# A change to a kernel

A Trainium2 kernel in Tile. Each change is traced through the code before it is run; then its result is given, and at the end why.

## The inputs

From the reference program:

~~~python
D_MODEL = 1024
BATCH = 1
SEQ = 1024
DEPTH = 1
ROPE_THETA = 10000.0
RMS_EPS = 1e-6
NEG_INF = -1e30
MLA_HEADS = 8
MLA_Q_RANK = 256
MLA_KV_RANK = 128
MLA_NOPE_DIM = 64
MLA_ROPE_DIM = 32
MLA_V_DIM = 64
MLA_QK_DIM = MLA_NOPE_DIM + MLA_ROPE_DIM
MLA_WIDTH = MLA_HEADS * MLA_V_DIM
Q_BLOCK = 128
DIL_CONFIGS = ((128, 1), (512, 4), (2048, 16))
DIL_GROUPS = len(DIL_CONFIGS)
DIL_HEADS_PER_GROUP = 8
DIL_HEAD_DIM = 64
DIL_HEADS = DIL_GROUPS * DIL_HEADS_PER_GROUP
DIL_QKV_WIDTH = DIL_HEADS * DIL_HEAD_DIM
DIL_WIDTH = DIL_HEADS_PER_GROUP * DIL_HEAD_DIM
IN_SPLITS = (MLA_Q_RANK, MLA_KV_RANK, MLA_ROPE_DIM, MLA_WIDTH,
             DIL_QKV_WIDTH, DIL_QKV_WIDTH, DIL_QKV_WIDTH, DIL_WIDTH,
             D_MODEL, D_MODEL)
IN_WIDTH = sum(IN_SPLITS)
kernel_name = "hybrid_mla_dilated_gated_encoder"
_drawn_inputs = setup_inputs
def setup_inputs(seed: int = 0) -> dict:
    key = jax.random.key(seed)
    ks = jax.random.split(key, 14)
    f32 = jnp.float32
    def normal(k, shape, fan_in):
        return jax.random.normal(k, shape, f32) * fan_in ** -0.5
    def gain(k, shape):
        return 1.0 + 0.02 * jax.random.normal(k, shape, f32)
    x = jax.random.normal(ks[0], (BATCH, SEQ, D_MODEL), f32)
    positions = jnp.broadcast_to(jnp.arange(SEQ, dtype=jnp.int32)[None, :], (BATCH, SEQ))
    return {
        "x": x,
        "positions": positions,
        "attn_norm_g": gain(ks[1], (DEPTH, D_MODEL)),
        "w_in": normal(ks[2], (DEPTH, D_MODEL, IN_WIDTH), D_MODEL),
        "b_gate": 0.02 * jax.random.normal(ks[3], (DEPTH, 2 * D_MODEL), f32),
        "mla_q_norm_g": gain(ks[4], (DEPTH, MLA_Q_RANK)),
        "mla_kv_norm_g": gain(ks[5], (DEPTH, MLA_KV_RANK)),
        "w_uq": normal(ks[6], (DEPTH, MLA_Q_RANK, MLA_HEADS * MLA_QK_DIM), MLA_Q_RANK),
        "w_ukv": normal(ks[7], (DEPTH, MLA_KV_RANK, MLA_HEADS * (MLA_NOPE_DIM + MLA_V_DIM)), MLA_KV_RANK),
        "w_o_mla": normal(ks[8], (DEPTH, MLA_WIDTH, D_MODEL), MLA_WIDTH),
        "w_o_dil": normal(ks[9], (DEPTH, DIL_WIDTH, D_MODEL), DIL_WIDTH),
        "w_out": normal(ks[10], (DEPTH, D_MODEL, D_MODEL), D_MODEL),
        "final_norm_g": gain(ks[11], (D_MODEL,)),
    }
def setup_inputs(seed=0):
    import zlib
    import numpy as np
    out = dict(_drawn_inputs(seed))
    spreads = {}
    factors = {'attn_norm_g': 8.0,
     'b_gate': 21.74,
     'mla_q_norm_g': 8.0,
     'mla_kv_norm_g': 8.0,
     'final_norm_g': 8.012}
    for name, (base, spread) in spreads.items():
        noise = np.random.default_rng([zlib.crc32(name.encode()), seed]).standard_normal(out[name].shape)
        drawn = base * np.exp(spread * noise) if base else spread * noise
        out[name] = __import__('jax').numpy.asarray(drawn.astype(out[name].dtype))
    for name, factor in factors.items():
        out[name] = (out[name] * factor).astype(out[name].dtype)
    return out
~~~

## The kernel

This version passes the check below. Parts that the changes do not touch are left out, as marked.

~~~python
from contextlib import ExitStack
import numpy as np
import concourse.bacc as bacc
import concourse.bass as bass
import concourse.tile as tile
from concourse import mybir
from concourse.bass_utils import run_bass_kernel_spmd
F32 = mybir.dt.float32
F32R = mybir.dt.float32r
I32 = mybir.dt.int32
AF = mybir.ActivationFunctionType
ALU = mybir.AluOpType
AX = mybir.AxisListType
PSUM = bass.MemoryType.PSUM
DRAM = bass.MemoryType.DRAM
S = 1024
D = 1024
EPS = 1e-6
NEG = -8e30
MAGIC = 12582912.0
INV_2PI = 0.15915493667125702
C_2PI = (6.28125, 0.0019350051879882812, 3.019915981956753e-07, 2.5579538487363607e-12)
PI_LO = 3.1415925
# ... lines 24 to 37 stand in the diff
            next(gen)
        except StopIteration as e:
            return e.value
class Net:
    def __init__(self, tc, a):
        self.tc, self.nc, self.a = tc, tc.nc, a
        self.owed = 0.0
    def feed(self, n):
        self.owed += n
        while self.owed >= 1:
            self.owed -= 1
            if self.manual:
                next(self.fill, None)
                continue
            with self.tc.issue_after(self.anchor.ins):
                next(self.fill, None)
    def dma(self, out, in_):
        out, in_ = (x.bitcast(F32) if x.dtype == F32R else x for x in (out, in_))
        self.nc.sync.dma_start(out=out, in_=in_)
    def mm3(self, out, lh, ll, rh, rl, start, stop, skip=False):
        mm = self.nc.tensor.matmul
        mm(out, lh, rh, start=start, stop=False, skip_group_check=skip)
        mm(out, lh, rl, start=False, stop=False, skip_group_check=skip)
        return mm(out, ll, rh, start=False, stop=stop, skip_group_check=skip)
    def split(self, raw, h, l, sub):
        self.nc.scalar.copy(out=h, in_=raw)
        sub.tensor_tensor(out=l, in0=raw, in1=h.bitcast(F32), op=ALU.subtract)
    def wload(self, src):
        raw = self.wp.tile([128, 8, 128], F32, name="w_raw")
        self.dma(raw, src)
        return raw
    def wtile(self, src, wp=None, n=8, bufs=4, raw=None):
        if raw is None:
            raw = self.wp.tile([128, 8, 128], F32, name="w_raw")
            self.dma(raw[:, :n], src)
        wp = wp or self.wp
        w = []
        for k in range(0, n, 4):
            m = min(4, n - k)
            h = wp.tile([128, 4, 128], F32R, name="w_h", bufs=bufs)
            l = wp.tile([128, 4, 128], F32R, name="w_l", bufs=bufs)
            self.split(raw[:, k:k + m], h[:, :m], l[:, :m], self.nc.gpsimd)
            w.append((h, l))
        return w
    def at(self, w, i):
        return tuple(x[:, i % 4] for x in w[i // 4])
    def proj_steps(self, w, half, pool):
        ps = pool.tile([128, 512], F32, name="pj")
        t = slice(half * 512, half * 512 + 512)
        for kc in range(8):
            self.mm3(ps, *self.at(w, kc), self.hTh[:, kc, t], self.hTl[:, kc, t], kc == 0, kc == 7)
            if kc < 7:
                yield
        return ps
    def constants(self, cp):
        nc, a = self.nc, self.a
        t = cp.tile([128, 1], F32, name="warm")
        nc.vector.memset(t, 0.0)
# ... lines 96 to 98 left out
        self.ident, self.ga, self.gq, self.hb, self.iv = c[:, 0:128], c[:, 128:136], c[:, 136:139], c[:, 139:155], c[:64, 155:156]
    def rsqrt(self, x, scale, pool, n):
# ... lines 101 to 103 left out
        v.tensor_scalar(out=x, in0=x, scalar1=scale, scalar2=EPS, op0=ALU.mult, op1=ALU.add)
# ... lines 105 to 111 left out
    def rsqrt_half(self, x, pool):
        v = self.nc.vector
        y, u = (pool.tile([128, 1], F32, name=f"rs_{c}") for c in "yu")
        self.nc.scalar.activation(out=y, in_=x, func=AF.Sqrt, scale=2.0)
# ... lines 116 to 127 left out
    def latent_proj(self, lp, wl, xp, pj):
# ... lines 129 to 135 left out
        for half in range(2):
            ps = [pj.tile([128, 512], F32, name="pj") for _ in range(4)]
            todo = []
            for kc in range(8):
# ... lines 140 to 144 left out
                for t in range(4):
                    todo.append((kc, t))
# ... lines 147 to 158 left out
            if half == 0:
                v.tensor_scalar(out=self.hb, in0=self.hb, scalar1=0.5, scalar2=None, op0=ALU.mult)
    def token_factors(self, xp, pp):
# ... lines 162 to 169 left out
        pt = pp.tile([128, 512], F32, name="pj")
# ... lines 171 to 175 left out
        self.dma(self.R, flat.partition_broadcast(128))
# ... lines 177 to 201 left out
    def rope(self, pa, pb, cos, sin, tp):
        nc = self.nc
        v = nc.vector
        m = [tp.tile([128, 512], F32, name=f"rope_m{i}") for i in range(4)]
# ... lines 206 to 226 left out
        for half in range(2):
# ... lines 228 to 253 left out
            m = tp.tile([64, 512], F32, name="rope_m0")
# ... lines 255 to 296 left out
    def dil_v(self, g, quad, tp, pj):
        nc, a = self.nc, self.a
        w = []
        for kk in range(2):
            raw = self.wp.tile([128, 4, 256], F32, name="w_raw")
            self.dma(raw, a["wv"][g * 2 + quad, kk])
            for k in range(0, 4, 2):
# ... lines 304 to 307 left out
                w.append((h, l))
        for t in range(8):
# ... lines 310 to 316 left out
            if g < 2:
# ... lines 318 to 320 left out
                x = slice(quad * 512, quad * 512 + 512)
# ... lines 322 to 326 left out
            else:
                st = tp.tile([128, 4, 64], F32, name="dv_s2")
                nc.scalar.mul(st, pv, f)
                self.dma(self.dv[2][128 * t:128 * t + 128, quad * 256:quad * 256 + 256], st.rearrange("p h d -> p (h d)"))
# ... lines 331 to 336 left out
            y = {}
            for i in range(2):
                for k in range(2):
                    x = y[i, k] = tp.tile([128, 512], F32, name=f"y{i}{k}", bufs=2)
                    c = kc + 4 * k
                    self.dma(x, a["xt"][i, :, c])
                    nc.scalar.mul(x, x, self.ga[:, c:c + 1])
            p.tensor_tensor(out=y[1, 1], in0=y[1, 0], in1=y[1, 1], op=ALU.add)
            p.tensor_tensor(out=y[1, 0], in0=y[0, 0], in1=y[1, 0], op=ALU.subtract)
            p.tensor_tensor(out=y[0, 0], in0=y[1, 1], in1=y[0, 0], op=ALU.subtract)
            p.tensor_tensor(out=y[0, 1], in0=y[0, 1], in1=y[0, 0], op=ALU.subtract)
            for i, x in enumerate((y[1, 1], y[0, 0], y[1, 0], y[0, 1])):
                self.split(x, self.sh[i][:, kc], self.sl[i][:, kc], nc.vector)
    def block_loads(self, n, item):
        raw = [self.raw_pools[n % 2].tile([128, 8, 128], F32, name="w_raw", bufs=2) for _ in range(2)]
        for i in range(2):
            self.dma(raw[i], self.a["wt"][item[0] + i])
        self.blk[n] = {(k, i): raw[i][:, 4 * k:4 * k + 4] for k in range(2) for i in range(2)}
    def block_minus(self, j, items):
        n, k = divmod(j, 7)
        if n < len(items) and k in (2, 3, 4, 6):
            b = self.blk[n]
            out, x, y = {2: ((0, 0), (0, 1), (0, 0)), 3: ((0, 1), (1, 1), (0, 1)), 4: ((0, 0), (1, 1), (0, 0)), 6: ((1, 0), (1, 0), (0, 0))}[k]
            self.nc.gpsimd.tensor_tensor(out=b[out], in0=b[x], in1=b[y], op=ALU.subtract)
    def block_operand(self, j, items):
        n, k = divmod(j, 7)
        if n < len(items):
            wp = (self.wp, self.wpx)[j % 2]
            h = wp.tile([128, 4, 128], F32R, name="w_h", bufs=4)
            l = wp.tile([128, 4, 128], F32R, name="w_l", bufs=4)
            self.split(self.blk[n][((0, 0), (1, 0), (0, 0), (0, 1), (0, 0), (1, 1), (1, 0))[k]], h, l, self.nc.gpsimd)
            self.opd[j] = h, l
    def block_product(self, j, ps):
        k = j % 7
        hx = lambda i, c: tuple(x[:, 4 * c:4 * c + 4, 512 * i:512 * i + 512] for x in (self.hTh, self.hTl))
        act = (lambda: hx(0, 0), lambda: hx(0, 1), lambda: self.s[0], lambda: self.s[2], lambda: self.s[1], lambda: self.s[3], lambda: hx(1, 1))[k]()
        w = self.opd.pop(j)
        out = ps["abcdacd"[k]]
        for kc in range(4):
            self.mm3(out, w[0][:, kc], w[1][:, kc], act[0][:, kc], act[1][:, kc], k < 4 and kc == 0, k in (1, 4, 5, 6) and kc == 3, skip=True)
    def block_steps(self, n, item, ps, tp):
        nc = self.nc
        v, act = nc.vector, nc.scalar
        a, b, c, d = (ps[x] for x in "abcd")
        tmp = {}
        def copied(i, x):
            tmp[i] = tp.tile([128, 512], F32, name="st_c", bufs=2)
            act.copy(out=tmp[i], in_=x)
        def both():
            tmp["t"] = tp.tile([128, 512], F32, name="st_t")
            v.tensor_tensor(out=tmp["t"], in0=d, in1=tmp[1], op=ALU.add)
        add = lambda x, i: v.tensor_tensor(out=x, in0=x, in1=tmp[i], op=ALU.add)
        steps = {
            2: [lambda: copied(0, a)],
            3: [lambda: add(b, 0)],
            4: [lambda: copied(1, c)],
            5: [both],
            6: [lambda: copied(2, a), lambda: add(a, "t")],
# ... lines 395 to 400 stand in the diff
        off = 64 if (g == 0 and which) else 0
        st = {}
        def tiles(half):
            for i in range(2):
                if g < 2:
                    st[i, half] = tp.tile([128, 2, 512], F32R, name=f"dq_st{i}{half}")
                else:
                    st[i, half] = st[i, 0] if half else tp.tile([128, S], F32, name=f"dq_st{i}0")
        def rope(half, pa, pb):
            c512 = slice(half * 512, half * 512 + 512)
            cos, sin = self.cos_d[:, c512], self.sin_d[:, c512]
            m = []
            def sines():
                for i, x in enumerate((pb, pa)):
                    m.append(tp.tile([128, 512], F32, name=f"rope_m{i}"))
                    v.tensor_tensor(out=m[i], in0=x, in1=sin, op=ALU.mult)
            def cosines():
                for x in (pa, pb):
                    v.tensor_tensor(out=x, in0=x, in1=cos, op=ALU.mult)
            def sums():
                v.tensor_tensor(out=pa, in0=pa, in1=m[0], op=ALU.subtract)
                v.tensor_tensor(out=pb, in0=pb, in1=m[1], op=ALU.add)
            return sines, cosines, sums
        def views(half, i, x):
            if g == 0:
                return x, [st[i, half][:, p] for p in range(2)]
            if g == 1:
                return x.rearrange("p (m r) -> p r m", r=4), [st[i, half][:, p].rearrange("p (r m) -> p r m", r=4) for p in range(2)]
            return x.rearrange("p (m b e) -> p e b m", b=8, e=2), [st[i, half].rearrange("p (e b m) -> p e b m", e=2, b=8)[:, :, :, 32 * half:32 * half + 32]]
        def high(half, o):
            tiles(half)
            for i in range(2):
                x, y = views(half, i, o[i])
                for e in ((slice(None),) if g < 2 else (0, 1)):
                    ix = (slice(None), e) if g == 2 else slice(None)
                    act.copy(out=y[0][ix], in_=x[ix])
        def low(half, o):
            if g < 2:
                for i in range(2):
                    x, y = views(half, i, o[i])
                    v.tensor_tensor(out=y[1], in0=x, in1=y[0].bitcast(F32), op=ALU.subtract)
        def store(half):
            for i in range(2):
                for j in range(4):
                    x = slice(32 * j, 32 * j + 32)
                    if g < 2:
# ... lines 447 to 453 stand in the diff
        put(8, r0[2])
        put(9, r1[0])
        put(10, lambda: high(0, (b, c)))
        put(10, r1[1])
        put(11, r1[2])
        put(11, lambda: low(0, (b, c)))
        put(12, lambda: high(1, (d, a)))
        put(12, lambda: store(0))
        put(12, lambda: low(1, (d, a)))
        put(13, lambda: store(1))
        return steps
    def blocks(self, items, tp, pp):
        self.blk, self.opd = {}, {}
        self.raw_pools = (self.wp, tp)
        self.s = [(h, l) for h, l in zip(self.sh, self.sl)]
        places = 7 * len(items)
        steps, ps = {}, {}
        for n in range(2):
            self.block_loads(n, items[n])
        for j in range(LEAD):
            self.block_minus(j, items)
            self.block_operand(j, items)
        self.block_minus(LEAD, items)
        with self.tc.manual_schedule():
            for x in range(1, places + 14):
                n, k = divmod(x - 1, 7)
                j = x - 1
                if j < places:
                    if k == 0:
                        ps[n] = {c: pp.tile([128, 512], F32, name=f"st_{c}{n % 2}") for c in "abcd"}
                        steps[n] = self.block_steps(n, items[n], ps[n], tp)
                    self.block_product(j, ps[n])
                todo = []
                for m, y in ((n, k + 1), (n - 1, k + 8)):
                    if m in steps:
                        todo += steps[m].pop(y, [])
                for f in todo:
                    f()
                self.block_operand(j + LEAD, items)
                self.block_minus(j + LEAD + 1, items)
                if j == places - 9:
                    self.raw = [self.wload(self.a["wt"][T_ZM + i]) for i in ZG[:2]]
                if j == places - 3:
                    self.ahead = self.wtile(None, raw=self.raw.pop(0))
                if k == 2 and n + 2 < len(items):
                    self.block_loads(n + 2, items[n + 2])
    def piece(self, src, j, half, zj, br, x, z):
        c = slice(half * 512, half * 512 + 512)
        self.dma(x, src[j][:, c])
        self.dma(z, self.zs[zj][:, c])
        self.nc.vector.tensor_tensor(out=x, in0=x, in1=z, op=ALU.mult)
        self.split(x, br[0][:, j, c], br[1][:, j, c], self.nc.gpsimd)
    def fillers(self):
        nc, tc, a = self.nc, self.tc, self.a
        todo = [(j, half) for j in range(4) for half in range(2)]
        with tc.tile_pool(name="zt", reuse_waits="tile", bufs=2, side="right") as tp:
            z_tile = lambda: tp.tile([128, 512], F32, name="zg_z")
            t_tile = lambda: tp.tile([128, 512], F32, name="zg_t")
            tiles = ZG
            src = lambda n: a["wt"][T_ZM + tiles[n]]
            raw, ahead = self.raw, self.ahead
            def after(i, half, ps):
                z, t = z_tile(), t_tile()
                c = slice(half * 512, half * 512 + 512)
                yield nc.vector.tensor_tensor(out=z, in0=ps, in1=self.R[:, c], op=ALU.mult)
                if i < 8:
                    yield nc.scalar.activation(out=t, in_=z, func=AF.Tanh, scale=0.5)
# ... lines 521 to 523 left out
                else:
                    yield nc.scalar.activation(out=t, in_=z, func=AF.Tanh, scale=0.5, bias=self.hb[:, i - 8:i - 7])
                    yield self.dma(self.gt[i - 8][:, c], t)
            self.tail = None
            for n, i in enumerate(tiles):
                w = ahead
                for half in range(2):
                    ps = self.pj.tile([128, 512], F32, name="pj")
                    t = slice(half * 512, half * 512 + 512)
                    for kc in range(8):
                        self.mm3(ps, *self.at(w, kc), self.hTh[:, kc, t], self.hTl[:, kc, t], kc == 0, kc == 7)
                        if half == 0 and kc == 0 and n + 2 < len(tiles):
                            raw.append(self.wload(src(n + 2)))
# ... lines 537 to 564 left out
        t_tile = lambda: self.ot.tile([128, 512], F32, name="gate")
# ... lines 566 to 574 left out
                if todo and todo[0][0] < self.mla_done:
                    j, h2 = todo.pop(0)
                    self.piece(self.ma, j, h2, j, self.brm, x_tile(), t_tile())
                yield
        while todo:
            while todo[0][0] >= self.mla_done:
                yield
            j, h2 = todo.pop(0)
            self.piece(self.ma, j, h2, j, self.brm, x_tile(), t_tile())
        for dt in range(8):
            if dt % 2 == 0:
                w = self.wtile(a["wom"][dt // 2], n=6)
            for half in range(2):
                c = slice(512 * half, 512 * half + 512)
                t, ps = yield from self.o_proj(0, dt, half, w, dt % 2 * 3, range(3), self.brm, t_tile(), self.pj)
                nc.vector.scalar_tensor_tensor(out=t, in0=t, scalar=1.0, in1=ps, op0=ALU.add, op1=ALU.mult)
                nc.gpsimd.tensor_tensor(out=m1[dt, half], in0=t, in1=m1[dt, half], op=ALU.add)
                self.early.append((half, dt))
                yield
                if self.stop:
                    return
    def o_proj(self, i, dt, half, w, w0, js, br, t, pp, w3=None):
        c = slice(512 * half, 512 * half + 512)
        ps = pp.tile([128, 512], F32, name="pj")
        self.dma(t, self.gt[8 * i + dt][:, c])
        for j in js:
            wh, wl = self.at(w3, dt) if j == 3 and w3 else self.at(w, w0 + j)
            self.mm3(ps, wh, wl, br[0][:, j, c], br[1][:, j, c], j == js[0], j == js[-1])
            if j < js[-1]:
                yield
        return t, ps
    def mla_attention(self, ap, pp):
        nc = self.nc
        v = nc.vector
        for pair in range(4):
            num = [self.bp.tile([128, 512], F32, name=f"num{i}") for i in range(2)]
            nm = ap.tile([128, 2, 8], F32, name="m_nm", bufs=2)
            den = ap.tile([128, 2, 8], F32, name="m_den", bufs=2)
            for hh in range(2):
                h = pair * 2 + hh
                q = self.op.tile([96, 2, S], F32R, name="op_a", bufs=2)
                k = self.op.tile([96, 2, S], F32R, name="op_b", bufs=2)
                vv = self.op.tile([128, 8, 128], F32R, name="op_c", bufs=2)
                self.dma(q[0:64], self.qn[64 * h:64 * h + 64])
                for c in range(2):
                    self.dma(q[64 + 16 * c:80 + 16 * c], self.qr[c][16 * h:16 * h + 16])
                self.dma(k[0:64], self.kn[64 * h:64 * h + 64])
                self.dma(k[64:96], self.kp)
                self.dma(vv, self.mv.rearrange("(c p) x -> p c x", p=128)[:, :, 128 * h:128 * h + 128])
                for u in range(4):
                    if u % 2 == 0:
                        av = self.avp.tile([128, 512], F32, name="av2")
                    P = []
                    for b2 in range(2):
                        qb = u * 2 + b2
                        qs = slice(128 * qb, 128 * qb + 128)
                        s = self.sp2.tile([128, S], F32, name="s_mla")
                        for kb in range(2):
# ... lines 633 to 639 stand in the diff
                    if hh and u % 2:
                        r = self.mla_factors(pair, u // 2, den, ap, pp)
                    a_out = av[:, 256 * (u % 2):256 * (u % 2) + 256]
                    for cp in range(4):
                        pt = pp.tile([128, 512], F32, name="pt", bufs=NB_PT)
                        for c2 in range(2):
                            for b2 in range(2):
# ... lines 647 to 653 stand in the diff
                        for c2 in range(2):
                            kc = cp * 2 + c2
                            s = slice(c2 * 256, c2 * 256 + 256)
                            nc.tensor.matmul(a_out, vv[:, kc], ph[:, s], start=kc == 0, stop=False)
                            nc.tensor.matmul(a_out, vv[:, kc], pl[:, s], start=False, stop=kc == 7)
                    if u % 2 == 1:
                        self.av_sum(av, num[u // 2][64 * hh:64 * hh + 64], ap)
                        if hh:
                            if pair == 3:
                                while self.brm is None:
                                    next(self.fill)
                            self.mla_finish(pair, u // 2, num, r, ap)
            self.mla_done = pair + 1
    def mla_factors(self, pair, half, den, ap, pp):
        nc = self.nc
        v = nc.vector
        d = ap.tile([128, 2, 4], F32, name="m_d", bufs=2)
        v.tensor_scalar(out=d, in0=den[:, :, 4 * half:4 * half + 4], scalar1=2.0, scalar2=None, op0=ALU.mult)
        v.reciprocal(out=d, in_=d)
        tp = pp.tile([128, 512], F32, name="pt", bufs=NB_PT)
        nc.tensor.transpose(tp[:8, :128], d.rearrange("p h b -> p (h b)"), self.ident)
        ds = ap.tile([128, 512], F32, name="av_t", bufs=2)[:8, :128]
        nc.scalar.copy(out=ds, in_=tp[:8, :128])
        self.dma(self.mr[pair, half].rearrange("h (b t) -> (h b) t", t=128), ds)
        r = ap.tile([128, 512], F32, name="bc", bufs=NB_BC)
        for hh in range(2):
            self.dma(r[64 * hh:64 * hh + 64], self.mr[pair, half, hh].partition_broadcast(64))
        return r
    def mla_finish(self, pair, half, num, r, ap):
        nc = self.nc
        c = slice(512 * half, 512 * half + 512)
        x = num[half]
        if pair < 3:
            nc.gpsimd.tensor_tensor(out=x, in0=x, in1=r, op=ALU.mult)
            self.dma(self.ma[pair][:, c], x)
            return
        z = ap.tile([128, 512], F32, name="bc", bufs=NB_BC)
        self.dma(z, self.zs[3][:, c])
        nc.gpsimd.tensor_tensor(out=z, in0=z, in1=r, op=ALU.mult)
        nc.vector.tensor_tensor(out=x, in0=x, in1=z, op=ALU.mult)
        self.split(x, self.brm[0][:, 3, c], self.brm[1][:, 3, c], nc.vector)
    def av_sum(self, av, out, ap, view=None):
        nc = self.nc
        t = ap.tile([128, 512], F32, name="av_t", bufs=2)[:64]
        nc.scalar.copy(out=t, in_=av[64:128])
        i0, i1 = av[0:64], t
        if view is not None:
            i0, i1 = view(i0), view(i1)
        nc.vector.tensor_tensor(out=out, in0=i0, in1=i1, op=ALU.add)
    def soft_block(self, s, mask, p, st, g, hh, b):
        nc = self.nc
        nm, den = st[:, g, 0, hh, b:b + 1], st[:, g, 1, hh, b:b + 1]
        nc.vector.tensor_tensor_reduce(out=p, in0=s, in1=mask, op0=ALU.add, op1=ALU.min, scale=-0.125, scalar=3e38, accum_out=nm)
        nc.scalar.activation(out=p, in_=p, func=AF.Exp, scale=-1.0, bias=nm, accum_out=den)
    def dil_head(self, pair, g, hh, st, nums, ap, dx, pp):
        nc = self.nc
        mm = nc.tensor.matmul
        h = 2 * pair + hh
# ... lines 712 to 725 left out
        def unit(u):
# ... lines 727 to 741 left out
            def maxima():
                p = x["p"] = dx.tile([128, 512], F32, name="p", bufs=3)
                for i in range(2):
# ... lines 745 to 747 left out
                    nc.vector.tensor_tensor_reduce(out=p[:, c], in0=x["s"][:, c], in1=mask, op0=ALU.add, op1=ALU.min, scale=-0.125, scalar=3e38, accum_out=st["st"][:, g, 0, hh, b:b + 1])
            def exponentials():
                for i in range(2):
# ... lines 751 to 753 left out
                    nc.scalar.activation(out=p, in_=p, func=AF.Exp, scale=-1.0, bias=nm, accum_out=den)
            def transposes():
                pt = pp.tile([128, 512], F32, name="pt", bufs=NB_PT)
# ... lines 757 to 805 left out
    def dil_classes(self, pair, st, nums, ap, dx, pp):
# ... lines 807 to 810 left out
        def load_qk():
            q = o["q"] = self.op.tile([128, 2, 8, 2, 64], F32, name="op_b", bufs=2)
            k = o["k"] = self.op.tile([128, 2, 8, 64], F32, name="op_a", bufs=2)
            for hh in range(2):
                h = 2 * pair + hh
# ... lines 816 to 820 left out
        def load_v():
            vz = o["v"] = self.op.tile([128, 16, 2, 64], F32, name="op_c", bufs=2)
            for hh in range(2):
                r, c = slice(64 * hh, 64 * hh + 64), slice(128 * pair + 64 * hh, 128 * pair + 64 * hh + 64)
                nc.gpsimd.memset(vz[r, :, 1 - hh], 0.0)
                self.dma(vz[r, :, hh], self.dv[2].rearrange("(j u) x -> j u x", u=16)[:, :, c])
        def unit(u):
# ... lines 828 to 842 left out
            def exponentials():
                nc.scalar.activation(out=x["p"], in_=x["p"], func=AF.Exp, scale=0.125)
            def transposes():
                pt = pp.tile([128, 512], F32, name="pt", bufs=NB_PT)
# ... lines 847 to 868 left out
    def dil_attention(self, ap, dx, pp):
        items, units, ends = [], [], {}
        for pair in range(4):
            st, nums = {}, {}
            for g in range(2):
                for hh in range(2):
                    items.append(self.dil_head(pair, g, hh, st, nums, ap, dx, pp))
            items.append(self.dil_classes(pair, st, nums, ap, dx, pp))
            ends[len(items) - 1] = self.combine(pair, st, nums, ap, dx, pp)
        for n, it in enumerate(items):
            for k, x in enumerate(it[2]):
                units.append((*x, n if k == len(it[2]) - 1 else None))
# ... lines 881 to 890 left out
        for t in range(-2, N + 11):
# ... lines 892 to 900 left out
            self.feed(DIL_FEED[g])
# ... lines 902 to 904 left out
            self.feed(DIL_FEED[g])
            do(t - 1, 5)
            if 1 <= t <= N:
                last = units[t - 1][-1]
                if last is not None:
                    if last + 2 < len(items):
                        items[last + 2][1]()
                    for k, f in ends.get(last, {}).items():
                        later.setdefault(t + 1 + k, []).append(f)
            for f in later.pop(t, []):
                f()
    def combine(self, pair, st, nums, ap, dx, pp):
# ... lines 917 to 929 left out
        def statistics():
            tp = pp.tile([128, 512], F32, name="pt", bufs=NB_PT)
# ... lines 932 to 934 left out
            self.dma(self.sd[pair].rearrange("g a h (b t) -> (g a h b) t", t=128), ts)
        def by_token():
            sn = o["sn"] = dx.tile([16, 3, 4, 64], F32, name="c_sn", bufs=1)
            for g in range(3):
                n = DIL[g]
                src = self.sd[pair, g].rearrange("a h t -> (a h t)")
# ... lines 941 to 958 left out
        def quotients():
# ... lines 960 to 964 left out
            self.dma(self.rr[pair].rearrange("y (x t) -> x y t", t=64), w[:, 0:3].rearrange("p g h t -> p (g h) t"))
        def spread(half, gs):
            c = slice(512 * half, 512 * half + 512)
            for g in gs:
                r = o[g, half] = ap.tile([128, 512], F32, name="bc", bufs=NB_BC)
                for h in range(2):
                    self.dma(r[64 * h:64 * h + 64], self.rr[pair, 2 * g + h, c].partition_broadcast(64))
        def weighted(half, gs):
# ... lines 973 to 977 left out
            if half and 2 in gs:
                self.dma(self.da[pair], nums[0])
# ... lines 980 to 982 left out
    def output(self, pp):
        nc, a, tc = self.nc, self.a, self.tc
        v = nc.vector
        with tc.tile_pool(name="w3", reuse_waits="tile", bufs=1) as w3p, tc.tile_pool(name="mg", reuse_waits="tile", bufs=1) as mp, tc.tile_pool(name="wo", reuse_waits="tile", bufs=1) as wp:
# ... lines 987 to 989 left out
            gates = [mp.tile([128, 512], F32, name="gate", bufs=5) for _ in range(5)]
# ... lines 991 to 1010 left out
            for n, (half, dt) in enumerate(order):
                c = slice(512 * half, 512 * half + 512)
                t = gates.pop() if gates else mp.tile([128, 512], F32, name="gate", bufs=5)
                if not early(half, dt):
                    if dt // 2 not in w:
                        w[dt // 2] = self.wtile(a["wom"][dt // 2], n=6)
                    t, ps = run_all(self.o_proj(0, dt, half, w[dt // 2], dt % 2 * 3, range(4), self.brm, t, pp, w3))
                else:
                    t, ps = run_all(self.o_proj(0, dt, half, None, 0, [3], self.brm, t, pp, w3))
# ... lines 1020 to 1026 left out
            with tc.tile_pool(name="fin", reuse_waits="tile", bufs=2) as tp:
# ... lines 1028 to 1034 left out
                def part(t, x, ss, i, lo, hi):
                    cs, ts = slice(lo, hi), slice(128 * t, 128 * t + 128)
                    oh, ol = (y[:, :, lo % 512:(hi - 1) % 512 + 1] for y in wo[lo // 512])
                    ps = pp.tile([128, 512], F32, name="pj")[:, :hi - lo]
# ... lines 1039 to 1063 left out
    def run(self):
        tc, nc = self.tc, self.nc
        with ExitStack() as ctx:
            dp = ctx.enter_context(tc.tile_pool(name="dram", bufs=1, space=DRAM))
            dt = lambda name, shape, d=F32: dp.tile(list(shape), d, name=name)
            self.qn, self.kn = dt("s_qn", (512, 2, S), F32R), dt("s_kn", (512, 2, S), F32R)
            self.qr, self.kp = dt("s_qr", (2, 128, 2, S), F32R), dt("s_kp", (32, 2, S), F32R)
            self.mv = dt("s_mv", (S, 1024), F32R)
            self.dq = [dt(f"s_dq{g}", (8, 2, 32, 2 if g < 2 else 1, S), F32R if g < 2 else F32) for g in range(3)]
            self.dk = [dt(f"s_dk{g}", (8, 2, 32, 2 if g < 2 else 1, S + (128 if g == 0 else 0)), F32R if g < 2 else F32) for g in range(3)]
            self.dv = [dt("s_dv0", (S + 128, 1024), F32R), dt("s_dv1", (S, 1024), F32R), dt("s_dv2", (S, 512))]
            self.zs, self.gt = dt("s_zs", (8, 128, S)), dt("s_gt", (16, 128, S))
            self.ma, self.da = dt("s_ma", (4, 128, S)), dt("s_da", (4, 128, S))
            self.mr, self.sd, self.rr = dt("s_mr", (4, 2, 2, 512)), dt("s_sd", (4, 3, 2, 2, S)), dt("s_rr", (4, 6, S))
            cp = ctx.enter_context(tc.tile_pool(name="const", reuse_waits="tile", bufs=1))
            self.constants(cp)
            self.rs, self.cst = dt("s_rs", (8, 128)), dt("s_cs", (64, 2, S))
            self.rcol = cp.tile([128, 8], F32, name="rcol")
            self.ht_pool = ExitStack()
            self.end_pools = ExitStack()
            self.brm_pool = ExitStack()
            self.wp = ctx.enter_context(tc.tile_pool(name="wp", reuse_waits="tile", bufs=2, side="right"))
            hp = self.ht_pool.enter_context(tc.tile_pool(name="ht", reuse_waits="tile", bufs=1, side="right"))
            self.R = hp.tile([128, S], F32, name="R")
            self.hTh = hp.tile([128, 8, S], F32R, name="hT_h")
            self.hTl = hp.tile([128, 8, S], F32R, name="hT_l")
            with tc.tile_pool(name="wpx", reuse_waits="tile", bufs=2, side="right") as self.wpx, tc.tile_pool(name="cosd", reuse_waits="tile", bufs=1, side="right") as dpool, ExitStack() as sums:
                with tc.tile_pool(name="pj_a", reuse_waits="tile", bufs=NB_A, space=PSUM) as pj, tc.tile_pool(name="dvp", reuse_waits="tile", bufs=3, side="right") as vp:
                    with tc.tile_pool(name="lp", reuse_waits="tile", bufs=1) as lp, tc.tile_pool(name="pj_l", reuse_waits="tile", bufs=8 - NB_A, space=PSUM) as pl:
                        with tc.tile_pool(name="wl", reuse_waits="tile", bufs=1) as wl, tc.tile_pool(name="xp", reuse_waits="tile", bufs=3) as xp:
                            self.latent_proj(lp, wl, xp, pj)
                            self.tables(xp)
                            self.token_factors(xp, pl)
                            m = cp.tile([128, 896], F32, name="masks")
                            for x, y, n in ((0, 1024, 256), (256, 896, 128), (384, 256, 512)):
                                self.dma(m[:, x:x + n], self.a["masks"][:, y:y + n])
                            self.mask0 = m[:, 64:320], m[:, 384:640], m[:, 640:896]
                            self.mask1 = m[:, 128:384], m[:, 0:256]
                        with tc.tile_pool(name="cosm", reuse_waits="tile", bufs=1) as mpool, tc.tile_pool(name="up", reuse_waits="tile", bufs=1) as lp:
                            self.cos_m, self.sin_m = self.table(mpool, "cs_m", 32)
                            self.cos_d, self.sin_d = self.table(dpool, "cs_d", 0)
                            up = self.up_weights(lp)
                            with tc.tile_pool(name="lt", reuse_waits="tile", bufs=2) as tp:
                                self.latents(up, lp, tp, pl)
                            self.dil_v(0, 0, vp, pj)
                            self.dil_v(0, 1, vp, pj)
                    sp = sums.enter_context(tc.tile_pool(name="sums", reuse_waits="tile", bufs=1))
                    with tc.tile_pool(name="bs", reuse_waits="tile", bufs=1) as tp:
                        self.block_sums(sp, tp)
                        self.dil_v(1, 0, vp, pj)
                    for g, quad in ((1, 1), (2, 0), (2, 1)):
                        self.dil_v(g, quad, vp, pj)
                    for x in (self.cos_d, self.sin_d):
                        for half in range(2):
                            c = slice(512 * half, 512 * half + 512)
                            nc.gpsimd.tensor_tensor(out=x[:, c], in0=x[:, c], in1=self.R[:, c], op=ALU.mult)
                    z = vp.tile([128, 8, 64], F32, name="zero", bufs=1)
                    nc.gpsimd.memset(z, 0.0)
                    for r in (0, S + 64):
                        self.dma(self.dv[0][r:r + 64].rearrange("r (a b) -> (r a) b", b=512), z.rearrange("p a b -> p (a b)"))
# ... lines 1124 to 1130 stand in the diff
            self.manual, self.whole = True, False
            self.fill = self.fillers()
            with tc.tile_pool(name="op", reuse_waits="tile", bufs=1) as self.op, tc.tile_pool(name="ap", reuse_waits="tile", bufs=1) as ap:
                with tc.tile_pool(name="dx", reuse_waits="tile", bufs=1) as dx, tc.tile_pool(name="pj_b", reuse_waits="tile", bufs=2, space=PSUM) as self.pj, \
                        tc.tile_pool(name="at_s", reuse_waits="tile", bufs=1, space=PSUM) as self.sp, tc.tile_pool(name="av_b", reuse_waits="tile", bufs=2, space=PSUM) as self.avp:
                    self.pt0 = [dx.tile([128, 19 * 128], F32R, name=f"pt0_{c}") for c in "hl"]
                    for x in self.pt0:
                        nc.gpsimd.memset(x.bitcast(F32).rearrange("p (s q) -> p s q", q=128)[:, 0:19:9], 0.0)
                    with tc.manual_schedule():
                        self.dil_attention(ap, dx, pp)
                        while not self.whole:
                            next(self.fill)
                        run_all(self.tail)
                        self.manual, self.tail = False, None
                self.pj = at.enter_context(tc.tile_pool(name="pj_c", reuse_waits="tile", bufs=1, space=PSUM))
                self.avp = at.enter_context(tc.tile_pool(name="av_c", reuse_waits="tile", bufs=NB_AV, space=PSUM))
                with tc.tile_pool(name="brd", reuse_waits="tile", bufs=1) as self.bp, tc.tile_pool(name="at_s2", reuse_waits="tile", bufs=2, space=PSUM) as self.sp2:
                    self.p_first = [self.bp.tile([128, S], F32, name="p", bufs=3)]
                    self.brd = [self.bp.tile([128, 4, S], F32R, name=f"brd_{c}") for c in "hl"]
                    self.dil_done = True
                    self.mla_attention(ap, pp)
                    self.stop = True
                    for _ in self.fill:
                        pass
            at.close()
            with tc.tile_pool(name="yo", reuse_waits="tile", bufs=5, space=PSUM) as py:
                self.output(py)
            self.end_pools.close()
def _layout(inputs):
    f = np.ascontiguousarray
    w = np.asarray(inputs["w_in"])[0].reshape(8, 128, 8096)
    ar = np.arange
    def cols(c):
        return f(w[:, :, c].transpose(1, 0, 2))
    tiles = [416 + 128 * i + ar(128) for i in range(4)]
    tiles += [5536 + 128 * i + ar(128) for i in range(4)]
    tiles += [6048 + 128 * i + ar(128) for i in range(16)]
    for g in range(3):
        for quad in range(2):
            for base in (928, 2464):
                for c in range(2):
                    tiles.append(np.concatenate([base + (g * 8 + quad * 4 + j) * 64 + c * 32 + ar(32) for j in range(4)]))
    wv = np.stack([cols(4000 + i * 256 + ar(256)).reshape(128, 2, 4, 256).transpose(1, 0, 2, 3) for i in range(6)])
    uq = np.asarray(inputs["w_uq"])[0].reshape(2, 128, 8, 96).transpose(1, 0, 2, 3)
    uq = np.concatenate([uq[..., s].reshape(128, 2, -1) for s in (slice(0, 64), slice(64, 80), slice(80, 96))], axis=2)
    ukv = np.asarray(inputs["w_ukv"])[0].reshape(128, 8, 2, 64).transpose(0, 2, 1, 3).reshape(128, 1024)
    wo = [np.asarray(inputs[n])[0].reshape(4, 128, 4, 2, 128).transpose(2, 1, 3, 0, 4) for n in ("w_o_mla", "w_o_dil")]
    i32 = np.float32(10000.0) ** (-ar(0, 64, 2, dtype=np.float32) / np.float32(64))
    i16 = np.float32(10000.0) ** (-ar(0, 32, 2, dtype=np.float32) / np.float32(32))
    q, c = ar(128)[:, None], ar(256)[None, :]
    band = (c >= q) & (c <= q + 128)
    m0 = np.stack([band, band & (c >= 64), band & (c < 192)], 1)
    m1 = np.stack([np.abs(q + 128 * b - c) <= 64 for b in range(2)], 1)
    mask = lambda m: f(np.where(m, np.float32(0), np.float32(NEG)).astype(np.float32))
    consts = np.zeros((128, 156), np.float32)
    consts[:, 0:128] = np.eye(128, dtype=np.float32)
    consts[:, 128:136] = np.asarray(inputs["attn_norm_g"])[0].reshape(8, 128).T
    consts[:, 136:138] = np.asarray(inputs["mla_q_norm_g"])[0].reshape(2, 128).T
# ... lines 1189 to 1219 left out
~~~

## The check

Each version is built for the chip and then run in the instruction-level simulator with its race detector on. The run must end, and the outputs must be finite and agree with the reference within bounds. A version can fail by a data race, a semaphore race, a deadlock, NaN or inf, wrong values, a read of memory that it has not written, or a refusal by the build. The simulator fills memory that was never written with NaN and refuses most reads of bytes that still belong to an earlier tile. Tile gives a tile its slot at its first write; tiles of one tag take their slots in the order in which the code first writes them, while other ready work may be reordered; a deadlock over slots is found when the kernel is built. The race detector takes semaphore waits and drains, with what follows from them, as order. Queue order serves between TensorE's matmuls and transposes, except in the row-tile case below; on another engine it does not order a compute instruction's write after an earlier compute instruction's read, whatever the distance. It also counts as data races, when nothing orders them, two engines on one PSUM bank and 32-partition quadrant, reads included; two matmuls from different row tiles of one tiling mode into one bank and quadrant; and two Pool instructions in which different Q7 cores both read or both write the same 16 partitions, the cores being counted from each operand's start partition. A wait on an engine's compute instruction covers its earlier compute instructions. Most reads of SBUF or PSUM bytes last written under another tensor's name are refused, padding included.

## Change 1, to the kernel above

~~~diff
--- before.py
+++ after.py
@@ -24,14 +24,15 @@
 QK_SCALE = float(np.float32(96.0 ** -0.5))
 FIRST_FEED = 19
 DIL_FEED = (1.43, 1.43, 2.5, 2)
-FEED = (0.95, 0.95)
+FEED = (0.58, 0.58, 0.58, 1.05)
 NB_BC = 5
 NB_A = 6
 NB_S, NB_PT, NB_AV = 2, 2, 1
 DIL = (1, 4, 16)
 T_ZM, T_QK = 0, 24
 LEAD = 5
-ZG = (4, 5, 6, 7, 0, 1, 2, 3, *range(16, 24), *range(8, 16))
+ZG = (4, 5, 6, 7, 0, 1, 2, 3, *range(16, 24))
+BLOCK_GATES = (8, 10, 12, 14)
 def run_all(gen):
     while True:
         try:
@@ -395,6 +396,25 @@
             7: [lambda: add(c, 2)],
             9: [lambda: add(d, 2)],
         }
+        put = lambda k, f: steps.setdefault(k, []).append(f)
+        if len(item) == 1:
+            def gate(i, half, x):
+                c = slice(512 * half, 512 * half + 512)
+                t = tp.tile([128, 512], F32, name=f"dq_st{i}{half}")
+                j = item[0] - T_ZM - 8 + i
+                def times():
+                    v.tensor_tensor(out=x, in0=x, in1=self.R[:, c], op=ALU.mult)
+                def tanh():
+                    act.activation(out=t, in_=x, func=AF.Tanh, scale=0.5, bias=self.hb[:, j:j + 1])
+                    self.dma(self.gt[j][:, c], t)
+                return times, tanh
+            for k, i, half, x in ((7, 0, 0, b), (7, 1, 1, a), (8, 1, 0, c), (10, 0, 1, d)):
+                def both_steps(k=k, i=i, half=half, x=x):
+                    times, tanh = gate(i, half, x)
+                    times()
+                    tanh()
+                put(k, both_steps)
+            return steps
         _, g, quad, which = item
         parts = 2 if g < 2 else 1
         dst = (self.dq if which == 0 else self.dk)[g][4 * quad:4 * quad + 4]
@@ -447,7 +467,6 @@
                         self.dma(dst[j, i, :, :, off + 512 * half:off + 512 * half + 512], st[i, half][x])
                     elif half:
                         self.dma(dst[j, i, :, 0], st[i, 0][x])
-        put = lambda k, f: steps.setdefault(k, []).append(f)
         r0, r1 = rope(0, b, c), rope(1, d, a)
         put(7, r0[0])
         put(8, r0[1])
@@ -633,7 +652,7 @@
                             ks = slice(512 * kb, 512 * kb + 512)
                             self.anchor = self.mm3(s[:, ks], q[:, 0, qs], q[:, 1, qs], k[:, 0, ks], k[:, 1, ks], True, True)
                         v.tensor_reduce(out=nm[:, hh, qb:qb + 1], in_=s, axis=AX.X, op=ALU.max, negate=True)
-                        self.feed(FEED[0])
+                        self.feed(FEED[pair])
                         p = self.p_first.pop() if self.p_first else self.bp.tile([128, S], F32, name="p", bufs=3)
                         nc.scalar.activation(out=p, in_=s, func=AF.Exp, bias=nm[:, hh, qb:qb + 1], accum_out=den[:, hh, qb:qb + 1])
                         P.append(p)
@@ -647,7 +666,7 @@
                                 kc = cp * 2 + c2
                                 o = c2 * 256 + b2 * 128
                                 self.anchor = nc.tensor.transpose(pt[:, o:o + 128], P[b2][:, 128 * kc:128 * kc + 128], self.ident)
-                        self.feed(FEED[1])
+                        self.feed(FEED[pair])
                         ph = ap.tile([128, 512], F32R, name="pt_h", bufs=2)
                         pl = ap.tile([128, 512], F32R, name="pt_l", bufs=2)
                         self.split(pt, ph, pl, v)
@@ -1124,7 +1143,7 @@
                         for p in range(2):
                             self.dma(self.dk[0][:, :, :, p, r:r + 64].rearrange("h c x t -> (c x) h t"), z[:64])
                 with tc.tile_pool(name="dt", reuse_waits="tile", bufs=1, side="right") as tp, tc.tile_pool(name="st", reuse_waits="tile", bufs=1, space=PSUM) as pp:
-                    self.blocks([(T_QK + (g * 2 + quad) * 4 + which * 2, g, quad, which) for quad in range(2) for g in range(3) for which in range(2)], tp, pp)
+                    self.blocks([(T_QK + (g * 2 + quad) * 4 + which * 2, g, quad, which) for quad in range(2) for g in range(3) for which in range(2)] + [(T_ZM + i,) for i in BLOCK_GATES], tp, pp)
             at = ExitStack()
             pp = ctx.enter_context(tc.tile_pool(name="at", reuse_waits="tile", bufs=1, space=PSUM))
             self.dil_done, self.mla_done, self.brm, self.early, self.stop = False, 0, None, [], False
~~~

### Trace

1. The diff, hunk by hunk.
- Constants: `FEED` becomes four values, `ZG` loses `range(8, 16)` (24 to 16 entries), and `BLOCK_GATES = (8, 10, 12, 14)` is new.
- `block_steps`: `put` moves up. A branch for one-element items reads PSUM tiles a to d, `self.R` and `self.hb`, writes tags `dq_st{i}{half}` in pool `dt`, and stores to `self.gt[j]`.
- The old `put` line is removed.
- Two calls become `self.feed(FEED[pair])`.
- `blocks` receives 12 + 4 = 16 items.

2. Indices. `T_ZM` is 0, so item[0] is 8, 10, 12, 14. `block_loads` fetches `wt[item[0] + i]`, i = 0, 1, which is tiles 8 to 15. `j = item[0] - T_ZM - 8 + i` gives 0, 1 for the first item, 4, 5 for the third and 6, 7 for the last. The filler stores tile i to `self.gt[i - 8]` with bias `self.hb[:, i - 8:i - 7]`, so both destination and bias column match. The remaining `range(16, 24)` fills gt[8..15]. `o_proj(0, dt, ...)` reads gt[0..7], now written in the block phase. All 16 rows have a writer.

3. Does each PSUM letter hold the product that the gate claims? The passing code names them: `rope(0, b, c)` and `rope(1, d, a)`, with i = 0 first. So b = (0, half 0), c = (1, half 0), d = (0, half 1), a = (1, half 1). The gate tuples `(7, 0, 0, b), (7, 1, 1, a), (8, 1, 0, c), (10, 0, 1, d)` agree.

4. Is each letter finished when read? Step y of an item runs after its product y-1. Products go to "abcdacd".
- b: product 1, then `add(b, 0)` at step 3; read at 7.
- a: products 0 and 4, then `add(a, "t")` at 6; read at 7.
- c: products 2 and 5, then `add(c, 2)` at 7; read at 8.
- d: products 3 and 6, then `add(d, 2)` at 9; read at 10.

No gate precedes its last addition. At key 7 the gate steps are appended behind `add(c, 2)`, and `tmp[2]` is still unharmed for step 9, since the next item's `copied(0, a)` takes the other of two `st_c` slots: the order is s0, s1, s0 for one item and s1, s0, s1 for the next.

5. PSUM reuse. The tags are `st_{c}{n % 2}`, one slot each, eight banks. Item n+2 first writes at key 15 of item n, and the gates end at key 10. Item 12 uses parity 0, whose previous owner, item 10, finished at key 13. The gate has VectorE and then ScalarE on one bank. The data chain (in-place multiply, then activation reading x) orders them, and products of the next item go to the other parity's banks.

6. Loop bounds. places = 7 * 16 = 112. The loop runs x to 125, so n reaches 17. Item 15 gets keys 8 to 14 while n = 16, so key 10 is executed. `block_operand` and `block_minus` stop by `n < len(items)`.

7. Raw weight slots. Item n loads into `raw_pools[n % 2]`, two slots. Item n's last operand, 7n+6, is issued at j = 7n+1, and `block_loads(n + 2)` comes at k = 2, later. The early load for the filler is at `j == places - 9` = 103 = 7*14+5. Item 14 (pool `wp`) issued its last operand at j = 99, so both slots are free. Before the change this was 75 = 7*10+5, the same phase.

8. Operand slots at `j == places - 3` = 109. Even operands live in `wp`, four slots: the last are 104, 106, 108, 110. `wtile` takes two, those of 104 and 106, whose products were issued before 109. Product 110 keeps its slot. Parity is unchanged because 112 and 84 are both even.

9. Staging tags. The gate tile is [128, 512] F32 under `dq_st00`, `dq_st11`, `dq_st10`, `dq_st01`. These tags already hold up to [128, 2, 512] or [128, S], 4 KiB, so no space is added. Item 11 has g = 2 and stores `dq_st00` and `dq_st10` at key 13, which is k = 5 of item 12. The first gate writes come at k = 6 of item 12. The ScalarE write waits for a DMA issued earlier in program order, so no cycle forms. Tag `dq_st01` is next written later still. Each tile is filled whole by the activation before its store, so no older bytes are read.

10. Legality. The multiply has PSUM in0 and SBUF in1. The Trainium skill's PSUM page warns that two PSUM tensor inputs make the second read as zeros; only one is here. The output is a 4-byte dtype. The activation reads PSUM and writes SBUF with a [128, 1] bias. The DMA source is SBUF. All are allowed.

11. Are `R`, `hb` and hT live and right? `self.R` is in pool `ht`, filled in `token_factors` before the blocks; the passing code multiplies `cos_d` by it there too. `hb` is halved in `latent_proj`. The filler's formula is tanh(0.5 * ps * R + hb), the same as the gate's. Numerically, the block scheme already feeds q and k, which enter an exponential, while a tanh is less sensitive.

12. Closures. `both_steps(k=k, i=i, half=half, x=x)` binds at definition, so late binding does no harm. `put` is defined before both users. The early return precedes `_, g, quad, which = item`. `FEED[pair]` has pair 0 to 3 and four entries.

13. Filler pace. Each tile gives about 16 yields, so the filler's projections fall from 384 to 256 while `DIL_FEED` is unchanged. Could they run out inside the dilated phase, so that `while not self.whole` or `run_all(self.tail)` meets a finished loop? Pairs 0 to 2 of MLA give 144 * 0.58 = 83 steps. A dilated output projection of 16 * 4 = 64 steps and some pieces would fit that. Pair 3 gives 48 * 1.05 = 50 steps, which fits 16 * 3 = 48 MLA projection steps. The projections therefore seem planned to end near the end of the dilated phase. Lines 537 to 564 and the unit counts are left out, so the handover cannot be traced. It remains a risk but no printed line breaks.

14. `while self.brm is None: next(self.fill)` at pair 3 still forces progress, and `for _ in self.fill` finishes after `stop`. The wait `while todo[0][0] >= self.mla_done` yields, so a slower feed only defers work to `output`, through `self.early`.

15. Weighing. Every printed new access closes. The riskiest is the gate read of a and d against the additions, closed by the keys in `6: [... add(a, "t")]` and `9: [lambda: add(d, 2)]`. The leftover doubt is the filler's handover in left-out lines. The forecast is a pass.

Verdict before the run: it passes the check (chance of passing: 77 in 100).

### Result

The version passed the check. It also gave the right result on a Trainium2 chip.

## Why change 1 passed

A near version deadlocked:

~~~text
DeadlockException: Deadlock detected!
Tile rope_m0_4844 (needed by I-4846, InstTensorTensor from kernel.py::407) is waiting for a slot of tag 'rope_m0' (without tag= or offset=, a tile's tag is its name) of pool 'dt' (bufs=1); all of that tag's slots are held by rope_m0_4793.
If the tiles on a line above must be live at the same time, raise bufs= for their tag or give some of them another tag.
  line 1238, in kernel: r = run_bass_kernel_spmd(program(arrays), [arrays], core_ids=[0])
  line 1233, in program: with tile.TileContext(nc, schedule_with_timeline_sim=True) as tc:
~~~

From that version to this one:

~~~diff
--- before.py
+++ after.py
@@ -401,14 +401,13 @@
             def gate(i, half, x):
                 c = slice(512 * half, 512 * half + 512)
-                z = tp.tile([128, 512], F32, name=f"rope_m{i}")
                 t = tp.tile([128, 512], F32, name=f"dq_st{i}{half}")
                 j = item[0] - T_ZM - 8 + i
                 def times():
-                    v.tensor_tensor(out=z, in0=x, in1=self.R[:, c], op=ALU.mult)
+                    v.tensor_tensor(out=x, in0=x, in1=self.R[:, c], op=ALU.mult)
                 def tanh():
-                    act.activation(out=t, in_=z, func=AF.Tanh, scale=0.5, bias=self.hb[:, j:j + 1])
+                    act.activation(out=t, in_=x, func=AF.Tanh, scale=0.5, bias=self.hb[:, j:j + 1])
                     self.dma(self.gt[j][:, c], t)
                 return times, tanh
-            for k, i, half, x in ((4, 0, 0, b), (7, 1, 1, a), (8, 1, 0, c), (10, 0, 1, d)):
+            for k, i, half, x in ((7, 0, 0, b), (7, 1, 1, a), (8, 1, 0, c), (10, 0, 1, d)):
                 def both_steps(k=k, i=i, half=half, x=x):
                     times, tanh = gate(i, half, x)
~~~

The place most easily broken is slot reuse in pool `dt`, `bufs=1`, where item 12, the first gate item, overlaps item 11, the last rope item. In one trip the loop `for m, y in ((n, k + 1), (n - 1, k + 8))` runs item 12's key 4 before item 11's key 11.

The near version's gate wrote `z`, named `rope_m0`, at key 4. Item 11 had filled `rope_m0` at key 9 (`put(9, r1[0])`) and reads it in `sums` at key 11 (`put(11, r1[2])`), placed after that write under `manual_schedule()`. The write waits for a slot whose last reader stands behind it. The message names `rope_m0` and the multiply writing `z`. That the holder `rope_m0_4793` is item 11's tile is likely, since the message does not name the item.

The passing version multiplies in place in PSUM, needing no `rope_m` tile, and starts at key 7. The key matters by itself too: `dq_st00` belongs to item 11 until its stores at key 13, the trip of item 12's key 6. In-place arithmetic at key 4 would probably meet that slot instead; not run.

The deciding rule comes from the message and the code: a tile's first write needs a free slot, and with a single-slot tag under `manual_schedule()` the previous holder's last access must not stand behind it on the same engine.

The trace in hindsight. The forecast was right. Step 9 decided it: item 11's last stores fall at k = 5 of item 12 and the first gate write at k = 6, so the wait points backward. Step 5 noted the in-place multiply but not that it avoids the `rope_m` tags, and step 15 ranked the additions on a and d above the slot overlap that the near version broke. 

Recounted: 112 places, x up to 125, 103 = 7*14+5, 48 feed calls per pair, 83.5 and 50.4 steps.

Step 13 rested on left-out lines and guessed at the filler's handover; the pass settles that doubt for the build and simulator, and the stated chip run gave the right result. Step 11's doubt about numerics is settled too.

To carry over. When new work is placed at the seam of a software pipeline under a manual schedule, list for every single-slot tag it writes the previous item's last access, by its trip and by the order in which the loop emits steps within a trip. If that access is on the write's engine, or depends on work behind the write, and the manual schedule fixes that engine's order, the new first write must come after it, unless `bufs=` is raised for the tag, the tile gets another tag, or the work is done in place without a new tile.
